# A change to a kernel

A Trainium2 kernel in raw Bass. Each change is traced through the code before it is run; then its result is given, and at the end why.

## The inputs

From the reference program:

~~~python
D_MODEL = 1024
BATCH = 1
SEQ = 256
DEPTH = 2
DEC_BATCH = 8
DEC_SEQ = 4
PAST_LEN = 1024
PAGE_SIZE = 128
N_HEADS_A = 8
HEAD_DIM_A = 64
MOBA_BLOCK = 256
MOBA_TOPK = 3
Q_CHUNK = 16
N_HEADS_R = 4
KEY_DIM_R = 128
VAL_DIM_R = 128
RET_CHUNK = 128
D_FF = 2816
EPS = 1e-6
NEG_INF = -1e30
W_A = N_HEADS_A * HEAD_DIM_A
W_RK = N_HEADS_R * KEY_DIM_R
W_RV = N_HEADS_R * VAL_DIM_R
SPLITS = (W_A, W_A, W_A, W_RK, W_RK, W_RV, W_RV, D_MODEL, D_MODEL)
D_IN = W_A * 3 + W_RK * 2 + W_RV * 2 + D_MODEL * 2
kernel_name = 'moba_retention_macaron_decode_step'
_drawn_inputs = setup_inputs
def setup_inputs(seed: int = 0) -> dict:
    key = jax.random.key(seed)
    ks = jax.random.split(key, 32)
    f32 = jnp.float32
    n_pages = PAST_LEN // PAGE_SIZE
    n_used = DEC_BATCH * n_pages
    n_pool = n_used + max(1, n_used // 4)
    def nrm(k, shape, scale):
        return jax.random.normal(k, shape, f32) * scale
    def gain(k, shape):
        return 1.0 + 0.05 * jax.random.normal(k, shape, f32)
    perm = jax.random.permutation(ks[5], n_pool).astype(jnp.int32)
    return {
        'x_prompt': nrm(ks[0], (BATCH, SEQ, D_MODEL), 1.0),
        'x_sample': nrm(ks[1], (DEC_BATCH, DEC_SEQ, D_MODEL), 1.0),
        'cache_k': nrm(ks[2], (DEPTH, n_pool, PAGE_SIZE, N_HEADS_A, HEAD_DIM_A), 1.0),
        'cache_v': nrm(ks[3], (DEPTH, n_pool, PAGE_SIZE, N_HEADS_A, HEAD_DIM_A), 1.0),
        'state_ret': nrm(ks[4], (DEPTH, DEC_BATCH, N_HEADS_R, KEY_DIM_R, VAL_DIM_R), 1.0),
        'page_table': perm[:n_used].reshape(DEC_BATCH, n_pages),
        'g_ffn1': gain(ks[6], (DEPTH, D_MODEL)),
        'w1_ffn1': nrm(ks[7], (DEPTH, D_MODEL, D_FF), D_MODEL ** -0.5),
        'w3_ffn1': nrm(ks[8], (DEPTH, D_MODEL, D_FF), D_MODEL ** -0.5),
        'w2_ffn1': nrm(ks[9], (DEPTH, D_FF, D_MODEL), D_FF ** -0.5),
        'g_mix': gain(ks[10], (DEPTH, D_MODEL)),
        'w_in': nrm(ks[11], (DEPTH, D_MODEL, D_IN), D_MODEL ** -0.5),
        'g_q': gain(ks[12], (DEPTH, HEAD_DIM_A)),
        'g_k': gain(ks[13], (DEPTH, HEAD_DIM_A)),
        'gn_gain': gain(ks[14], (DEPTH, W_RV)),
        'gn_bias': nrm(ks[15], (DEPTH, W_RV), 0.02),
        'w_pa': nrm(ks[16], (DEPTH, W_A, D_MODEL), W_A ** -0.5),
        'w_pr': nrm(ks[17], (DEPTH, W_RV, D_MODEL), W_RV ** -0.5),
        'w_o': nrm(ks[18], (DEPTH, D_MODEL, D_MODEL), D_MODEL ** -0.5),
        'g_ffn2': gain(ks[19], (DEPTH, D_MODEL)),
        'w1_ffn2': nrm(ks[20], (DEPTH, D_MODEL, D_FF), D_MODEL ** -0.5),
        'w3_ffn2': nrm(ks[21], (DEPTH, D_MODEL, D_FF), D_MODEL ** -0.5),
        'w2_ffn2': nrm(ks[22], (DEPTH, D_FF, D_MODEL), D_FF ** -0.5),
    }
def setup_inputs(seed=0):
    import zlib
    import numpy as np
    out = dict(_drawn_inputs(seed))
    spreads = {}
    factors = {'gn_bias': 6.427, 'g_q': 2.889}
    for name, (base, spread) in spreads.items():
        noise = np.random.default_rng([zlib.crc32(name.encode()), seed]).standard_normal(out[name].shape)
        drawn = base * np.exp(spread * noise) if base else spread * noise
        out[name] = __import__('jax').numpy.asarray(drawn.astype(out[name].dtype))
    for name, factor in factors.items():
        out[name] = (out[name] * factor).astype(out[name].dtype)
    return out
~~~

## The kernel

This version passes the check below. Parts that the changes do not touch are left out, as marked.

~~~python
from contextlib import ExitStack
import math
import numpy as np
import concourse.bass as bass
from concourse import mybir
F32 = mybir.dt.float32
F32R = mybir.dt.float32r
I32 = mybir.dt.int32
ALU = mybir.AluOpType
ACT = mybir.ActivationFunctionType
AX = mybir.AxisListType.X
ds = bass.ds
P = 128
D_MODEL, D_FF, DEPTH = 1024, 2816, 2
SEQ, DEC_BATCH, DEC_SEQ = 256, 8, 4
TS = DEC_BATCH * DEC_SEQ
T = SEQ + TS
PAST, PAGE, N_POOL = 1024, 128, 80
N_PAGES = PAST // PAGE
H_A, D_A = 8, 64
H_R, D_R = 4, 128
# ... lines 22 to 26 left out
CW = 2 * P
# ... lines 28 to 43 left out
    v = layer * SLABS + n
    return v % 4, v // 4
ZQ, ZK, ZV, ZQR, ZKR, ZVR, TOK, ZGR, ZGA, ZN = 0, 4, 8, 12, 16, 20, 24, 40, 44, 52
# ... lines 47 to 53 stand in the diff
    C_AT[_name] = (_at, _n)
    _at += _n
C_N = _at
GL = 3 * KC + 2 * H_R + 2
G_FFN1, G_MIX, G_FFN2, G_GN, G_GB, G_Q, G_K = 0, 8, 16, 24, 28, 32, 33
G_PARTS = ((G_FFN1, KC), (G_MIX, KC), (G_FFN2, KC), (G_GN, H_R), (G_GB, H_R), (G_Q, 1), (G_K, 1))
# ... lines 60 to 63 left out
def constants():
    c = {n: np.zeros((P, w), np.float64) for n, w in C_SHAPES}
    r = np.arange(P)
    c["ident"][:] = np.eye(P)
# ... lines 68 to 70 left out
    c["causal"][:, 0:P] = np.where(d <= 0, d, -1e32)
    d = np.arange(SEQ)[None, :] - (r[:, None] + P)
    c["causal"][:, P:] = np.where(d <= 0, d, -1e32)
    q, h, jb = r % 4, (r // 4) % H_A, r // 32
    s8 = np.array([8.0 * slope(x) for x in h])
    c["pastb"][:] = s8[:, None] * (r[None, :] - q[:, None])
    c["pageb"][:] = s8[:, None] * (P * np.arange(N_PAGES)[None, :] - PAST)
    for g in range(2):
        for t in range(TS):
            ok = (t // 4 == 4 * g + jb) & (t % 4 <= q)
            c["newb"][:, g * TS + t] = np.where(ok, s8 * (t % 4 - q), NEG)
    ks = D_R ** -0.5
    for hh in range(H_R):
        lg = log_decay(hh)
        d = np.arange(SEQ)[None, :] - r[:, None]
        m = np.where(d >= 0, np.exp(lg * np.maximum(d, 0)), 0.0) * ks
        c["decay"][:, hh * SEQ:(hh + 1) * SEQ] = m
        for t in range(2):
            c["kdecay"][:, t * H_R + hh] = np.exp(lg * (SEQ - 1.0 - (t * P + r))) * ks
        c["kdecay"][:, 2 * H_R + hh] = np.exp(lg * (DEC_SEQ - 1.0 - r % 4)) * ks
        i = np.arange(TS)
# ... lines 92 to 98 stand in the diff
    return slabs if slabs <= 2 else 2 * (slabs - 1)
class Signal:
    def __init__(self, sem, per_layer, credit=0, step=1):
        self.sem, self.per_layer, self.credit, self.step = sem, per_layer, credit, step
    def after(self, layer, n):
        return (layer * self.per_layer + (n + self.credit)) * self.step
def trunk(nc, x_prompt, x_sample, cache_k, cache_v, state_ret, page_table, g_ffn1, w1_ffn1, w3_ffn1, w2_ffn1,
# ... lines 106 to 108 left out
    with ctx:
        def sb(name, shape, dt=F32):
            return ctx.enter_context(nc.sbuf_tensor(name, shape, dt))
        def signal(name, per_layer=1, credit=0, step=1):
            return Signal(ctx.enter_context(nc.semaphore(name)), per_layer, credit, step)
# ... lines 114 to 143 left out
        v_tok = over("v_tok", [P, 3, 512], F32, TOK * chunk)
        kd_tok = over("kd_tok", [P, 3, 512], F32, TOK * chunk + 6144)
        vr_tok = over("vr_tok", [P, 3, 512], F32, TOK * chunk + 12288)
        oa_hi = over("oa_hi", [P, 4, T], F32R, ZQ * chunk)
        oa_lo = over("oa_lo", [P, 4, T], F32R, ZK * chunk)
        or_hi = over("or_hi", [P, 4, T], F32R, ZQR * chunk)
        or_lo = over("or_lo", [P, 4, T], F32R, ZKR * chunk)
# ... lines 151 to 153 left out
        k_tok = o_all[:, :, :, :].rearrange("p a c t -> p (a c t)")[:, 0:1536].rearrange("p (t n) -> p t n", t=3)
        oT, orT = o_all[:, 0], o_all[:, 1]
        wk = work[:, :, :].rearrange("p a n -> p (a n)")
        squares = wk[:, 0:KC * T].rearrange("p (c t) -> p c t", c=KC)
        pair_flat = pair_buf[:, :, :, :, :].rearrange("p a b c t -> p (a b c t)")
        qk_squares = pair_flat.rearrange("p (c t) -> p c t", c=8)
        squares_r = pair_flat[:, 0:4 * T].rearrange("p (c t) -> p c t", c=4)
        state_p = pair_flat[:, 4 * T:4 * T + 512].rearrange("p (h e) -> p h e", h=H_R)
# ... lines 162 to 174 stand in the diff
            at, n = C_AT[name]
            return const[:, at + lo:at + (n if hi is None else hi)]
        ident, ones, heads = cst("ident"), cst("ones"), cst("heads")
        ps = ctx.enter_context(nc.psum_tensor("ps", [P, 8, 512], F32))
# ... lines 179 to 202 left out
        tok_act = signal("tok_act", 3)
        tok_dve = signal("tok_dve", 1)
        kv_stored = signal("kv_stored", 4, 0, 16)
        state_loaded = [signal(f"state_loaded{s}", 2, 0, 16) for s in range(2)]
# ... lines 207 to 215 stand in the diff
        ret_dve = signal("ret_dve", H_R)
        gn_mean, gn_cen, gn_sq, gn_var, gn_ln, gn_rstd = (signal(n) for n in ("gn_mean", "gn_cen", "gn_sq", "gn_var", "gn_ln", "gn_rstd"))
        gr_silu, or_done, or_hi_done, or_lo_done = (signal(n) for n in ("gr_silu", "or_done", "or_hi_done", "or_lo_done"))
# ... lines 219 to 255 left out
        def _(sp):
# ... lines 257 to 265 left out
            for layer in range(DEPTH):
# ... lines 267 to 282 left out
                def load_state(h):
                    src = state_ret[ds(layer, 1), :, h, :, :].rearrange("l b d e -> d (l b) e")
                    sp.dma_start(state[:, h % 2], src).then_inc(state_loaded[h % 2].sem, 16)
                def store_state(h):
                    sp.wait_ge(ret_dve.sem, ret_dve.after(layer, h + 1))
                    sp.dma_start(state_sample[ds(layer, 1), :, h, :, :].rearrange("l b d e -> d (l b) e"),
                                 state[:, h % 2]).then_inc(state_stored[h % 2].sem, 16)
# ... lines 290 to 306 left out
                sp.wait_ge(ret_act.sem, ret_act.after(layer, H_R))
# ... lines 308 to 320 left out
        def _(pool):
# ... lines 322 to 324 left out
            for layer in range(DEPTH):
# ... lines 326 to 342 left out
                wait(tok_act, 1)
                pool.dma_start(k_prompt[ds(layer, 1), 0].rearrange("l (t p) h d -> p (l t) (h d)", p=P),
                               k_tok[:, 0:2, :]).then_inc(kv_stored.sem, 16)
                pool.dma_start(k_sample[ds(layer, 1)].rearrange("l b s h d -> (l b s) (h d)"),
                               k_tok[0:TS, 2, :]).then_inc(kv_stored.sem, 16)
                wait(tok_act, 2)
                pool.dma_start(v_prompt[ds(layer, 1), 0].rearrange("l (t p) h d -> p (l t) (h d)", p=P),
                               v_tok[:, 0:2, :]).then_inc(kv_stored.sem, 16)
                pool.dma_start(v_sample[ds(layer, 1)].rearrange("l b s h d -> (l b s) (h d)"),
                               v_tok[0:TS, 2, :]).then_inc(kv_stored.sem, 16)
# ... lines 353 to 359 left out
            pool.dma_start(y_sample.rearrange("b s d -> (b s) d"), stage[0:TS, 2, :]).then_inc(y_stored.sem, 16)
            pool.wait_ge(y_stored.sem, 32)
        @block.scalar
        def _(act):
# ... lines 364 to 373 left out
            for layer in range(DEPTH):
                def hi(q, k, chunks=KC):
# ... lines 376 to 378 left out
                    act.activation(w_hi[:, k % 2, 0:chunks * CW], raw[:, at, 0:chunks * CW], ACT.Copy).then_inc(hi_done.sem, 1)
# ... lines 380 to 396 left out
                def up_hi(f, i, buf):
                    act.wait_ge(up_prod.sem, up_prod.after(layer, f * UP_PAIRS + 1) + i)
                    act.activation(hid_hi[:, ds(i * 2, 2), :], hid_f[:, buf], ACT.Copy).then_inc(hid_hi_done.sem, 1)
# ... lines 400 to 452 left out
                def k_transposed(u, half):
                    if half == 0:
# ... lines 455 to 464 stand in the diff
                        cols = slice(256 * n, min(256 * n + 256, PAST + TS))
                        last = act.activation(S[:, g, cols], S[:, g, cols], ACT.Exp, bias=small[:, g, 8 + n:9 + n],
                                              scale=SCALE_A, accum_out=small[:, g, 16 + n:17 + n])
                    last.then_inc(sm_exp.sem, 1)
                def sample_transposed(g):
                    act.wait_ge(sm_tr.sem, sm_tr.after(layer, g + 1))
                    act.activation(probT[:, g].rearrange("p n r -> p (n r)").rearrange("p (a m) -> p a m", a=2),
                                   ps[:, 2:4, :], ACT.Copy).then_inc(sm_tr_act.sem, 1)
                def heads_out(g):
                    act.wait_ge(pv_tr.sem, pv_tr.after(layer, g + 1))
                    for half in range(2):
                        rows = slice(64 * half, 64 * half + 64)
                        src = ps[rows, 6, :].rearrange("p (c j h q) -> p c j h q", c=4, j=4, q=4)[:, :, :, half, :]
# ... lines 478 to 483 stand in the diff
                def ret_state_p(h):
                    act.wait_ge(ret_out.sem, ret_out.after(layer, h + 1))
                    act.activation(state_p[:, h, :], ps[:, 6, 0:P], ACT.Copy).then_inc(ret_act.sem, 1)
                for u in range(2 * N_PAGES):
                    k_transposed(u, 0)
                    if u % 2 == 0:
# ... lines 490 to 502 stand in the diff
                        hi_, tile = i % 4, i // 4
                        cols = slice(0, P) if tile == 0 else slice(P, 3 * P)
                        last = act.activation(prob_p[hb][:, hi_, cols], prob_p[hb][:, hi_, cols], ACT.Exp,
# ... lines 506 to 508 left out
                def prompt_transposed(hb):
# ... lines 510 to 512 left out
                    act.activation(probT_p[:, :, :].rearrange("p h k -> p (h k)")[:, 0:512], ps[:, 4, :], ACT.Copy).then_inc(pp_tr_act.sem, 1)
                def prompt_out(hb):
                    act.wait_ge(pp_out.sem, pp_out.after(layer, hb + 1))
                    act.activation(oT[:, 2 * hb:2 * hb + 2, 0:SEQ], ps[:, 2 + hb, :].rearrange("p (c t) -> p c t", c=2), ACT.Copy)\
# ... lines 517 to 520 left out
                hi_slab(ZIN + 15)
                sample_transposed(1)
                act.wait_ge(z_done.sem, z_done.after(layer, evicted(14)))
# ... lines 524 to 537 stand in the diff
                act.wait_ge(z_done.sem, z_done.after(layer, evicted(18)))
                act.activation(z[:, ZGA:ZGA + KC, :], z[:, ZGA:ZGA + KC, :], ACT.Sigmoid).then_inc(gates_done.sem, 1)
                prompt_exp(0)
# ... lines 541 to 545 left out
                act.activation(squares_r, ps[:, 2:6, 0:T], ACT.Ln, bias=eps_col, scale=1.0 / D_R).then_inc(gn_ln.sem, 1)
# ... lines 547 to 552 left out
                act.activation(or_hi[:, :, :], orT, ACT.Copy).then_inc(or_hi_done.sem, 1)
# ... lines 554 to 559 left out
                act.activation(oa_hi[:, :, :], oT, ACT.Copy).then_inc(oa_hi_done.sem, 1)
# ... lines 561 to 563 left out
                act.activation(z[:, ZV:ZV + 4, :], z[:, ZV:ZV + 4, :], ACT.Sigmoid)
                act.activation(z[:, ZVR:ZVR + 4, :], z[:, ZVR:ZVR + 4, :], ACT.Sigmoid).then_inc(gates_done.sem, 1)
                def merge_hi(i):
                    act.wait_ge(merged.sem, merged.after(layer, i + 1))
                    act.activation(mg_hi[:, 2 * i:2 * i + 2, :], hid_f[:, i % 2], ACT.Copy).then_inc(mg_hi_done.sem, 1)
# ... lines 569 to 591 left out
            for t in range(3):
                rows = P if t < 2 else TS
                act.activation(stage[0:rows, t, 0:512], ps[0:rows, 2 * t, :], ACT.Copy).then_inc(last_act.sem, 1)
        @block.tensor
        def _(pe):
# ... lines 597 to 601 left out
            for c in range(KC):
                for t in range(3):
                    rows = P if t < 2 else TS
# ... lines 605 to 609 left out
            pe.transpose(ps[:, 0, 0:DEPTH * GL], gain_rows[:, :], ident[0:DEPTH * GL, 0:DEPTH * GL]).then_inc(first_tr.sem, 1)
            pe.wait_ge(gains_done.sem, 1)
            for layer in range(DEPTH):
                def half_slab(q, n, t, bank, hi, lo, k0, chunks, start=True, stop=True):
                    if t == 0:
                        pe.wait_ge(split_done.sem, split_done.after(layer, n + 1) + q * 4)
                    for k in range(chunks):
                        cols = slice(k * CW + t * P, k * CW + t * P + P)
# ... lines 618 to 624 left out
                def slab_by_chunks(n, bank, hi, lo, ready, before):
                    pe.wait_ge(split_done.sem, split_done.after(layer, n + 1))
                    for k in range(KC):
                        if k % 2 == 0:
                            pe.wait_ge(ready.sem, ready.after(layer, before + k // 2 + 1))
                        for t in range(2):
                            cols = slice(k * CW + t * P, k * CW + t * P + P)
# ... lines 632 to 665 left out
                def quarter(m, t, part):
# ... lines 667 to 670 left out
                    for k in range(4 * part, 4 * part + 4):
                        cols = slice(k * CW + t * P, k * CW + t * P + P)
                        last = triple(ps[:, t, 0:T], w_hi[:, m % 2, cols], w_lo[:, slot(layer, ZIN + m)[0], cols],
# ... lines 674 to 681 left out
                def qk_sums(n):
                    pe.wait_ge(qk_sq.sem, qk_sq.after(layer, n + 1))
                    if n:
                        pe.wait_ge(qk_ln.sem, qk_ln.after(layer, n))
# ... lines 686 to 696 stand in the diff
                    pe.wait_ge(kt_act.sem, kt_act.after(layer, 2 * u + half))
                    pe.wait_ge(kt_dve.sem, kt_dve.after(layer, 2 * u + half))
                    for j in range(2):
                        for c in range(4):
                            last = pe.transpose(ps[:, 4 + j, c * P:(c + 1) * P], kv[:, u % 2, 2 * half + j, c * P:(c + 1) * P], ident)
# ... lines 702 to 723 left out
                for u in range(2 * N_PAGES):
# ... lines 725 to 730 left out
                    if u == 2:
                        pe.wait_ge(qk_done.sem, qk_done.after(layer, 2))
                        for g in range(2):
                            for c in range(4):
                                last = pe.matmul(ps[:, 7, g * TS:(g + 1) * TS], q_blocks[:, c, 4 * g:4 * g + 4, :].rearrange("p b n -> p (b n)"),
                                                 z[:, ZK + c, SEQ:T], start=c == 0, stop=c == 3)
# ... lines 737 to 755 stand in the diff
                        pe.wait_ge(tok_act.sem, tok_act.after(layer, 3))
                        pe.wait_ge(sc_read.sem, sc_read.after(layer, 16))
                    else:
                        pe.wait_ge(sm_tr_act.sem, sm_tr_act.after(layer, 1))
                        pe.wait_ge(sm_tr_dve.sem, sm_tr_dve.after(layer, 1))
                    for n in range(N_PAGES):
                        pe.transpose(ps[:, 2 + n // 4, (n % 4) * P:(n % 4 + 1) * P], S[:, g, n * P:(n + 1) * P], ident)
                    pe.transpose(ps[0:TS, 6, 0:P], S[:, g, PAST:PAST + TS], ident).then_inc(sm_tr.sem, 1)
                def value_unit(v):
                    g, n = v // 8, v % 8
                    if n == 0:
# ... lines 767 to 770 left out
                        pe.matmul(ps[:, 7, :], probT_new[:, g, :], v_tok[0:TS, 2, :], start=True, stop=False, skip_group_check=True)
                    for j in range(4):
                        if j % 2 == 0:
                            pe.wait_ge(kv_loaded[n % 2][j // 2].sem, kv_loaded[n % 2][j // 2].after(layer, 8 + v // 2 + 1))
                        rows = slice(32 * j, 32 * j + 32)
                        last = pe.matmul(ps[rows, 7, :], probT[:, g, n, rows], kv[:, n % 2, j, :],
# ... lines 777 to 779 left out
                def values_transposed(g):
# ... lines 781 to 783 left out
                    for c in range(4):
                        last = pe.transpose(ps[:, 6, c * (P - 8):c * (P - 8) + P], o_sample[:, c * P:(c + 1) * P], ident)
                    last.then_inc(pv_tr.sem, 1)
                def ret_inner(h):
                    if h:
                        pe.wait_ge(ret_in.sem, ret_in.after(layer, h))
                    else:
                        pe.wait_ge(sm_tr_act.sem, sm_tr_act.after(layer, 2))
                    kr, qr = z[:, ZKR + h, :], z[:, ZQR + h, :]
# ... lines 793 to 815 stand in the diff
                    else:
                        pe.wait_ge(sm_tr_dve.sem, sm_tr_dve.after(layer, 2))
# ... lines 818 to 825 stand in the diff
                def prompt_scores(hb):
                    if hb == 0:
                        pe.wait_ge(ret_dve.sem, ret_dve.after(layer, H_R))
                        pe.wait_ge(ret_act.sem, ret_act.after(layer, H_R))
# ... lines 830 to 832 left out
                    for i in (0, 2, 1, 3):
                        h = 4 * hb + i
                        rows = slice(64 * (h % 2), 64 * (h % 2) + 64)
                        q, k = z[rows, ZQ + h // 2, :], z[rows, ZK + h // 2, :]
# ... lines 837 to 842 left out
                        last = pe.matmul(far, q[:, P:SEQ], k[:, 0:SEQ], start=True, stop=True)
# ... lines 844 to 854 left out
                def prompt_out(hb):
                    pe.wait_ge(pp_tr_act.sem, pp_tr_act.after(layer, hb + 1))
                    pe.wait_ge(pp_tr_dve.sem, pp_tr_dve.after(layer, hb + 1))
                    for i in range(4):
                        h = 4 * hb + i
                        out = ps[64 * (i % 2):64 * (i % 2) + 64, 2 + hb, (i // 2) * SEQ:(i // 2 + 1) * SEQ]
                        cols = slice(h * D_A, (h + 1) * D_A)
                        pe.matmul(out[:, 0:P], v_tok[:, 0, cols], probT_p[:, i, 0:P], start=True, stop=True)
                        pe.matmul(out[:, P:SEQ], v_tok[:, 0, cols], probT_p[:, i, P:SEQ], start=True, stop=False)
                        last = pe.matmul(out[:, P:SEQ], v_tok[:, 1, cols], probT_p[:, i, SEQ:384], start=False, stop=True)
                    last.then_inc(pp_out.sem, 1)
                def group_mean():
                    pe.wait_ge(ret_o_read.sem, ret_o_read.after(layer, H_R))
                    pe.wait_ge(pp_biased.sem, pp_biased.after(layer, 1))
                    for h in range(H_R):
                        last = pe.matmul(ps[:, 2 + h, 0:T], ones, orT[:, h, :], start=True, stop=True)
                    last.then_inc(gn_mean.sem, 1)
                def group_var():
                    pe.wait_ge(gn_sq.sem, gn_sq.after(layer, 1))
                    for h in range(H_R):
# ... lines 875 to 886 left out
                value_unit(2)
                ret_inner(0)
# ... lines 889 to 894 stand in the diff
                ret_states(0)
# ... lines 896 to 901 stand in the diff
                quarter(15, 1, 1)
                ret_states(1)
                quarter(16, 0, 0)
# ... lines 905 to 916 stand in the diff
                value_unit(9)
                quarter(17, 1, 0)
# ... lines 919 to 973 left out
            for t in range(3):
                rows = P if t < 2 else TS
# ... lines 976 to 979 left out
        def _(dve):
# ... lines 981 to 1005 left out
            for layer in range(DEPTH):
# ... lines 1007 to 1018 left out
                def x_add(i, slab_n, bank, factor, last_of=None):
                    dve.wait_ge(slab_used.sem, slab_used.after(layer, slab_n + 1 if last_of is None else 0))
                    dve.scalar_tensor_tensor(xT[:, 2 * i:2 * i + 2, :], ps[:, bank:bank + 2, 0:T], factor,
                                             xT[:, 2 * i:2 * i + 2, :], ALU.mult, ALU.add).then_inc(x_done.sem, 1)
# ... lines 1023 to 1037 left out
                def up_gated(f, i, slabs, buf):
                    dve.wait_ge(rms_rstd.sem, rms_rstd.after(layer, 2 * f + 1))
                    dve.wait_ge(slab_used.sem, slab_used.after(layer, slabs + 1) + i * 2)
                    dve.tensor_tensor(silu[:, buf], ps[:, 4 * buf:4 * buf + 2, 0:T], rstd2, ALU.mult).then_inc(up_gate.sem, 1)
                def up_linear(f, i, slabs, buf):
                    dve.wait_ge(slab_used.sem, slab_used.after(layer, slabs + 2) + i * 2)
                    dve.tensor_tensor(hid_f[:, buf], ps[:, 4 * buf + 2:4 * buf + 4, 0:T], rstd2, ALU.mult).then_inc(up_read.sem, 1)
                def up_product(f, i, buf):
                    dve.wait_ge(silu_done.sem, silu_done.after(layer, f * UP_PAIRS + 1) + i)
                    dve.wait_ge(up_read.sem, up_read.after(layer, f * UP_PAIRS + 1) + i)
                    dve.tensor_tensor(hid_f[:, buf], silu[:, buf], hid_f[:, buf], ALU.mult).then_inc(up_prod.sem, 1)
# ... lines 1049 to 1094 left out
                def z_copy(m):
                    dve.wait_ge(slab_used.sem, slab_used.after(layer, ZIN + m + 1))
                    dve.tensor_tensor(z[:, 2 * m:2 * m + 2, :], ps[:, 2 * m:2 * m + 2, 0:T], rstd2, ALU.mult).then_inc(z_done.sem, 1)
                def z_half(m, t):
# ... lines 1099 to 1102 left out
                    dve.tensor_tensor(z[:, z_place(m) + t, :], ps[:, t, 0:T], rstd[:, :], ALU.mult).then_inc(z_done.sem, 1)
                def qk_norm(n, g):
                    dve.wait_ge(qk_rstd.sem, qk_rstd.after(layer, n + 1))
                    dve.scalar_tensor_tensor(z[:, 4 * n:4 * n + 4, :], z[:, 4 * n:4 * n + 4, :], gain[:, g:g + 1], qk_squares[:, 4 * n:4 * n + 4, :],
                                             ALU.mult, ALU.mult).then_inc(qk_done.sem, 1)
# ... lines 1108 to 1119 left out
                for c in range(4):
                    for half in range(2):
                        rows, col = slice(64 * half, 64 * half + 64), 8 * c + 4 * half
                        last = dve.tensor_copy(q_blocks[rows, c, :, col:col + 4],
                                               z[rows, ZQ + c, SEQ:T].rearrange("p (b q) -> p b q", b=8))
# ... lines 1125 to 1135 left out
                def scores_read(u):
                    g, n = u // 8, u % 8
                    dve.wait_ge(sc_done.sem, sc_done.after(layer, u + 1))
                    dve.scalar_tensor_tensor(S[:, g, n * P:(n + 1) * P], ps[:, 6, 0:P], cst("pageb", n, n + 1),
                                             cst("pastb"), ALU.add, ALU.add)
                    dve.tensor_reduce(page_sum[:, g, n:n + 1], ps[:, 6, 0:P], AX, ALU.add).then_inc(sc_read.sem, 1)
                def new_scores_read():
                    dve.wait_ge(new_scores.sem, new_scores.after(layer, 1))
                    dve.tensor_tensor(S[:, :, PAST:PAST + TS], ps[:, 7, 0:2 * TS].rearrange("p (g t) -> p g t", g=2),
                                      cst("newb").rearrange("p (g t) -> p g t", g=2), ALU.add).then_inc(new_read.sem, 1)
                kdecay = cst("kdecay").rearrange("p (t h) -> p t h", t=3)
# ... lines 1147 to 1153 stand in the diff
                    last.then_inc(tok_dve.sem, 1)
                def sample_bias(g):
                    dve.wait_ge(new_read.sem, new_read.after(layer, 1))
# ... lines 1157 to 1161 left out
                    link(dve.scalar_tensor_tensor(score, gate4, least, cst("rank"), ALU.is_equal, ALU.mult))
                    link(dve.tensor_reduce(sg[:, 37:38], score, AX, ALU.max))
                    dve.tensor_scalar(drop[:, 0:4], score, sg[:, 37:38], NEG, ALU.is_equal, ALU.mult)
                    dve.tensor_reduce(bmax[:, 0:4], S[:, g, 0:PAST].rearrange("p (b n) -> p b n", b=4), AX, ALU.max)
                    link(dve.tensor_reduce(bmax[:, 4:5], S[:, g, PAST:PAST + TS], AX, ALU.max))
                    link(dve.tensor_tensor(bmax[:, 0:4], bmax[:, 0:4], drop[:, 0:4], ALU.add))
                    link(dve.tensor_reduce(sg[:, 38:39], bmax, AX, ALU.max))
                    link(dve.tensor_scalar(sg[:, 39:40], sg[:, 38:39], -SCALE_A, None, ALU.mult))
                    dve.tensor_scalar(sg[:, 8:13], drop, sg[:, 39:40], None, ALU.add).then_inc(sm_bias.sem, 1)
                def sample_norm(g):
# ... lines 1172 to 1175 left out
                    dve.tensor_scalar(S[:, g, :], S[:, g, :], sg[:, 23:24], None, ALU.mult).then_inc(sm_norm.sem, 1)
                def sample_transposed(g):
                    dve.wait_ge(sm_tr.sem, sm_tr.after(layer, g + 1))
                    dve.tensor_copy(probT_new[:, g, :], ps[0:TS, 6, 0:P]).then_inc(sm_tr_dve.sem, 1)
# ... lines 1180 to 1195 left out
                def ret_operands(h):
# ... lines 1197 to 1199 left out
                    inn, inn_s = inner[h % 2], inner_s[h % 2]
                    decay = cst("decay", h * SEQ, (h + 1) * SEQ)
                    dve.tensor_tensor(inn[:, 0:SEQ], ps[:, 2, 0:SEQ], decay, ALU.mult)
# ... lines 1203 to 1213 stand in the diff
                    dve.scalar_tensor_tensor(st, st, math.exp(log_decay(h) * DEC_SEQ), ps[:, 4:6, :], ALU.mult, ALU.add)\
                       .then_inc(ret_dve.sem, 1)
                def values_out(g):
# ... lines 1217 to 1220 left out
                def prompt_bias(hb):
                    dve.wait_ge(pp_scores.sem, pp_scores.after(layer, hb + 1))
                    m = mx[:, 8 * hb:8 * hb + 8]
                    for i in range(4):
                        s8 = 8.0 * slope(4 * hb + i)
                        near, far = ps[:, 6, i * P:(i + 1) * P], ps[:, 4 + i % 2, i // 2 * SEQ:(i // 2 + 1) * SEQ]
                        dve.scalar_tensor_tensor(prob_p[hb][:, i, 0:P], cst("causal", 0, P), s8, near, ALU.mult, ALU.add)
                        last = dve.scalar_tensor_tensor(prob_p[hb][:, i, P:384], cst("causal", P), s8, far, ALU.mult, ALU.add)
# ... lines 1229 to 1232 left out
                    dve.tensor_scalar(m, m, -SCALE_A, None, ALU.mult).then_inc(pp_max.sem, 1)
                def prompt_norm(hb):
# ... lines 1235 to 1237 left out
                    dve.tensor_tensor(prob_p[hb][:, :, 0:P], prob_p[hb][:, :, 0:P], m[:, 0:4].unsqueeze(2).to_broadcast([P, 4, P]), ALU.mult)
                    dve.tensor_tensor(prob_p[hb][:, :, P:384], prob_p[hb][:, :, P:384], m[:, 4:8].unsqueeze(2).to_broadcast([P, 4, 2 * P]), ALU.mult)\
# ... lines 1240 to 1246 left out
                def group_center():
                    dve.wait_ge(gn_mean.sem, gn_mean.after(layer, 1))
                    dve.scalar_tensor_tensor(orT, ps[:, 2:6, 0:T], -1.0 / D_R, orT, ALU.mult, ALU.add).then_inc(gn_cen.sem, 1)
                def group_scale():
                    dve.wait_ge(gn_cen.sem, gn_cen.after(layer, 1))
                    dve.wait_ge(gn_rstd.sem, gn_rstd.after(layer, 1))
                    link(dve.tensor_tensor(orT, orT, squares_r, ALU.mult))
                    for h in range(H_R):
                        last = dve.tensor_scalar(orT[:, h, :], orT[:, h, :], gain[:, G_GN + h:G_GN + h + 1], gain[:, G_GB + h:G_GB + h + 1],
                                                 ALU.mult, ALU.add)
                    link(last)
                def group_gate():
                    dve.wait_ge(gr_silu.sem, gr_silu.after(layer, 1))
                    dve.tensor_tensor(orT, orT, z[:, ZGR:ZGR + 4, :], ALU.mult).then_inc(or_done.sem, 1)
# ... lines 1261 to 1272 left out
                lo_slab(ZIN + 14)
                sample_norm(1)
                z_half(13, 1)
# ... lines 1276 to 1301 stand in the diff
                prompt_bias(0)
                z_half(18, 0)
# ... lines 1304 to 1326 left out
                def merge(i):
# ... lines 1328 to 1337 left out
                    dve.tensor_tensor(hid_f[:, i % 2], z[:, a:a + 2, :], ps[:, bank + 2:bank + 4, 0:T], ALU.mult).then_inc(proj_read.sem, 1)
# ... lines 1339 to 1377 left out
            dve.scalar_tensor_tensor(xT[:, KC - 2:KC, :], ps[:, 6:8, 0:T], 0.5, xT[:, KC - 2:KC, :], ALU.mult, ALU.add).then_inc(x_done.sem, 1)
            dve.wait_ge(last_tr.sem, 1)
            for t in range(3):
                rows = P if t < 2 else TS
                dve.tensor_copy(stage[0:rows, t, 512:1024], ps[0:rows, 2 * t + 1, :]).then_inc(last_dve.sem, 1)
# ... lines 1383 to 1398 left out
~~~

## The check

Each version is built for the chip and then run in the instruction-level simulator with its race detector on. The run must end, and the outputs must be finite and agree with the reference within bounds. A version can fail by a data race, a semaphore race, a deadlock, NaN or inf, wrong values, a read of memory that it has not written, or a refusal by the build. The simulator fills memory that was never written with NaN and refuses most reads of bytes that still belong to an earlier tile.

## Change 1, to the kernel above

~~~diff
--- before.py
+++ after.py
@@ -47,7 +47,7 @@
 def z_place(m):
     return 2 * m if m < 12 else 2 * m + (ZGR - 24) if m < 18 else ZV + 2 * (m - 18) if m < 20 else ZVR + 2 * (m - 20)
 C_SHAPES = (("ident", 128), ("ones", 128), ("heads", 128), ("causal", 384), ("pastb", P), ("pageb", N_PAGES), ("newb", 2 * TS),
-            ("decay", H_R * SEQ), ("kdecay", 3 * H_R), ("qdecay", H_R * TS), ("batch", DEC_BATCH),
+            ("decay", H_R * SEQ), ("kdecay", 3 * H_R), ("qdecay", H_R * TS), ("batch", 2), ("pick", 2 * TS),
             ("rank", 4), ("sdecay", H_R * TS))
 C_AT, _at = {}, 0
 for _name, _n in C_SHAPES:
@@ -92,7 +92,10 @@
         c["qdecay"][:, hh * TS:(hh + 1) * TS] = np.exp(lg * (i % 4 + 1.0))[None, :]
         ok = (r[:, None] // 4 == i[None, :] // 4) & (i[None, :] % 4 >= r[:, None] % 4)
         c["sdecay"][:, hh * TS:(hh + 1) * TS] = np.where(ok, np.exp(lg * np.maximum(i[None, :] % 4 - r[:, None] % 4, 0)), 0) * ks
-    c["batch"][:] = (r[:, None] // 4) == np.arange(DEC_BATCH)[None, :]
+    c["batch"][:] = (r[:, None] % TS) // 4 == 2 * (r[:, None] // TS) + np.arange(2)[None, :]
+    for n in range(2):
+        t = np.arange(TS)[None, :]
+        c["pick"][:, n * TS:(n + 1) * TS] = (r[:, None] % TS == t) & (t // 4 == 2 * (r[:, None] // TS) + n)
     c["rank"][:] = np.arange(1, 5)[None, :]
     return np.concatenate([c[n] for n, _ in C_SHAPES], axis=1).astype(np.float32)
 def evicted(slabs):
@@ -162,13 +165,14 @@
         o_sample = pair_flat[:, 4 * T + 512:4 * T + 1024]
         inner = [pair_flat[:, n * 448:n * 448 + 384] for n in range(2)]
         inner_s = [pair_flat[0:TS, n * 448 + 384:n * 448 + 416] for n in range(2)]
+        read_s = pair_flat[:, 896:1152]
         q_dec = [pair_flat[:, n * 448 + 416:n * 448 + 448] for n in range(2)]
         S = attn_s[:, :].rearrange("p (g k) -> p g k", g=2)
         state = attn_s[:, 0:2048].rearrange("p (a b e) -> p a b e", a=2, b=8)
         kT = work[:, :, :].rearrange("p s (j n) -> p s j n", j=4)
         probT = wk[:, 0:2048].rearrange("p (g n r) -> p g n r", g=2, n=N_PAGES)
         probT_new = wk[0:TS, 2048:2304].rearrange("p (g r) -> p g r", g=2)
-        v_masked = wk[0:TS, 2304:3328].rearrange("p (b e) -> p b e", b=8)
+        v_masked = wk[:, 2304:3328].rearrange("p (h n e) -> p h n e", h=H_R, n=2)
         probT_p = wk[:, 2304:3840].rearrange("p (h k) -> p h k", h=4)
         prob_p = [over(f"prob_p{n}", [P, 4, 384], F32, (ZQR * chunk, TOK * chunk + 6144)[n]) for n in range(2)]
         def cst(name, lo=0, hi=None):
@@ -207,9 +211,11 @@
         state_stored = [signal(f"state_stored{s}", 2, 0, 16) for s in range(2)]
         state_p_stored = signal("state_p_stored", 1, 0, 16)
         inner_done = signal("inner_done", H_R)
+        ret_read = signal("ret_read", H_R)
+        ret_read_out = signal("ret_read_out", H_R)
         ret_in = signal("ret_in", H_R)
         ret_o = signal("ret_o", H_R)
-        ret_masked = signal("ret_masked", H_R)
+        ret_masked = signal("ret_masked")
         ret_o_read = signal("ret_o_read", H_R)
         ret_out = signal("ret_out", H_R)
         ret_act = signal("ret_act", H_R)
@@ -455,10 +461,10 @@
                         act.wait_ge(sc_done.sem, sc_done.after(layer, u - 1))
                     act.wait_ge(kv_used.sem, kv_used.after(layer, 2 * u + half + 1))
                     act.activation(kT[:, u % 2, 2 * half, :], ps[:, 4, :], ACT.Copy).then_inc(kt_act.sem, 1)
-                def token_rows(n, tr, tok):
+                def token_rows(rows, tr, tok):
                     act.wait_ge(tr_done.sem, tr_done.after(layer, tr))
                     act.activation(tok[:, 0:2, :], ps[:, 2:4, :], ACT.Copy)
-                    act.activation(tok[0:TS, 2, :], ps[0:TS, 7, :], ACT.Copy).then_inc(tok_act.sem, 1)
+                    act.activation(tok[0:rows, 2, :], ps[0:rows, 7, :], ACT.Copy).then_inc(tok_act.sem, 1)
                 def sample_exp(g):
                     act.wait_ge(sm_bias.sem, sm_bias.after(layer, g + 1))
                     for n in range(5):
@@ -478,6 +484,9 @@
                         last = act.activation(oT[rows, :, SEQ + 16 * g:SEQ + 16 * g + 16].rearrange("p c (j q) -> p c j q", j=4),
                                               src, ACT.Copy)
                     last.then_inc(pv_out.sem, 1)
+                def ret_state_read(h):
+                    act.wait_ge(ret_read.sem, ret_read.after(layer, h + 1))
+                    act.activation(read_s, ps[:, 3, 0:2 * P], ACT.Copy).then_inc(ret_read_out.sem, 1)
                 def ret_output(h):
                     act.wait_ge(ret_o.sem, ret_o.after(layer, h + 1))
                     act.activation(orT[:, h, :], ps[:, 3, 0:T], ACT.Copy).then_inc(ret_o_read.sem, 1)
@@ -490,13 +499,13 @@
                         hi_slab(ZIN + 6 + u // 2)
                     k_transposed(u, 1)
                     if u == 3:
-                        token_rows(0, 1, k_tok)
+                        token_rows(TS, 1, k_tok)
                     if u == 5:
-                        token_rows(1, 2, v_tok)
+                        token_rows(TS, 2, v_tok)
                     if u == 11:
                         sample_exp(0)
                     if u == 14:
-                        token_rows(2, 4, vr_tok)
+                        token_rows(P, 4, vr_tok)
                 def prompt_exp(hb):
                     act.wait_ge(pp_max.sem, pp_max.after(layer, hb + 1))
                     for i in range(8):
@@ -524,14 +533,18 @@
                 act.activation(z[:, ZGR:ZGR + 4, :], z[:, ZGR:ZGR + 4, :], ACT.Silu).then_inc(gr_silu.sem, 1)
                 hi_slab(ZIN + 16)
                 act.wait_ge(kv_stored.sem, kv_stored.after(layer, 4))
+                ret_state_read(0)
                 ret_output(0)
                 ret_state_p(0)
+                ret_state_read(1)
                 ret_output(1)
                 hi_slab(ZIN + 17)
                 ret_state_p(1)
+                ret_state_read(2)
                 ret_output(2)
                 hi_slab(ZIN + 18)
                 ret_state_p(2)
+                ret_state_read(3)
                 ret_output(3)
                 ret_state_p(3)
                 hi_slab(ZIN + 19)
@@ -686,11 +699,15 @@
                     for c in range(4):
                         last = pe.matmul(ps[:, 4 + c, 0:T], heads, qk_squares[:, 4 * n + c, :], start=True, stop=True)
                     last.then_inc(qk_sum.sem, 1)
-                def token_major(zc):
+                def token_major(zc, copies):
                     for c in range(4):
-                        for t in range(3):
-                            rows = P if t < 2 else TS
-                            last = pe.transpose(ps[0:rows, (2, 3, 7)[t], c * P:(c + 1) * P], z[:, zc + c, t * P:t * P + rows], ident)
+                        for t in range(2):
+                            pe.transpose(ps[:, 2 + t, c * P:(c + 1) * P], z[:, zc + c, t * P:(t + 1) * P], ident)
+                        if copies == 1:
+                            last = pe.transpose(ps[0:TS, 7, c * P:(c + 1) * P], z[:, zc + c, SEQ:T], ident)
+                        else:
+                            for j in range(copies):
+                                last = pe.matmul(ps[j * TS:(j + 1) * TS, 7, c * P:(c + 1) * P], z[:, zc + c, SEQ:T], ident, start=True, stop=True)
                     last.then_inc(tr_done.sem, 1)
                 def transposes(u, half):
                     pe.wait_ge(kv_loaded[u % 2][half].sem, kv_loaded[u % 2][half].after(layer, u // 2 + 1))
@@ -737,19 +754,19 @@
                         last.then_inc(new_scores.sem, 1)
                     if u == 3:
                         pe.wait_ge(new_read.sem, new_read.after(layer, 1))
-                        token_major(ZK)
+                        token_major(ZK, 1)
                     if u == 5:
                         pe.wait_ge(z_done.sem, z_done.after(layer, evicted(6)))
                         pe.wait_ge(tok_act.sem, tok_act.after(layer, 1))
-                        token_major(ZV)
+                        token_major(ZV, 1)
                     if u == 10:
                         pe.wait_ge(z_done.sem, z_done.after(layer, evicted(10)))
                         pe.wait_ge(tok_act.sem, tok_act.after(layer, 2))
-                        token_major(ZKR)
+                        token_major(ZKR, 4)
                     if u == 14:
                         pe.wait_ge(z_done.sem, z_done.after(layer, evicted(12)))
                         pe.wait_ge(tok_dve.sem, tok_dve.after(layer, 1))
-                        token_major(ZVR)
+                        token_major(ZVR, 4)
                 def transpose_probs(g):
                     pe.wait_ge(sm_norm.sem, sm_norm.after(layer, g + 1))
                     if g == 0:
@@ -793,23 +810,30 @@
                     pe.matmul(ps[:, 2, 0:256], kr[:, 0:P], qr[:, 0:SEQ], start=True, stop=True)
                     pe.matmul(ps[:, 2, 256:384], kr[:, P:SEQ], qr[:, P:SEQ], start=True, stop=True)
                     pe.matmul(ps[0:TS, 2, 384:384 + TS], kr[:, SEQ:T], qr[:, SEQ:T], start=True, stop=True).then_inc(inner_done.sem, 1)
-                def ret_outputs(h):
+                def ret_state_read(h):
                     pe.wait_ge(ret_in.sem, ret_in.after(layer, h + 1))
                     if h:
                         pe.wait_ge(ret_o_read.sem, ret_o_read.after(layer, h))
+                    pe.wait_ge(state_loaded[h % 2].sem, state_loaded[h % 2].after(layer, h // 2 + 1))
+                    for j in range(4):
+                        last = pe.matmul(ps[j * TS:(j + 1) * TS, 3, 0:2 * P], q_dec[h % 2], state[:, h % 2, 2 * j:2 * j + 2, :],
+                                         start=True, stop=True)
+                    last.then_inc(ret_read.sem, 1)
+                def ret_outputs(h):
+                    pe.wait_ge(ret_in.sem, ret_in.after(layer, h + 1))
+                    pe.wait_ge(ret_read_out.sem, ret_read_out.after(layer, h + 1))
                     cols = slice(h * D_R, (h + 1) * D_R)
-                    inn, inn_s, qd = inner[h % 2], inner_s[h % 2], q_dec[h % 2]
+                    inn, inn_s = inner[h % 2], inner_s[h % 2]
                     pe.matmul(ps[:, 3, 0:P], vr_tok[:, 0, cols], inn[:, 0:P], start=True, stop=True)
                     pe.matmul(ps[:, 3, P:SEQ], vr_tok[:, 0, cols], inn[:, P:SEQ], start=True, stop=False)
                     pe.matmul(ps[:, 3, P:SEQ], vr_tok[:, 1, cols], inn[:, SEQ:384], start=False, stop=True)
                     pe.matmul(ps[:, 3, SEQ:T], vr_tok[0:TS, 2, cols], inn_s, start=True, stop=True, skip_group_check=True)
-                    pe.wait_ge(state_loaded[h % 2].sem, state_loaded[h % 2].after(layer, h // 2 + 1))
-                    for b in range(DEC_BATCH):
-                        last = pe.matmul(ps[:, 3, SEQ + 4 * b:SEQ + 4 * b + 4], state[:, h % 2, b, :], qd[:, 4 * b:4 * b + 4],
+                    for n in range(2):
+                        last = pe.matmul(ps[:, 3, SEQ:T], read_s[:, n * P:(n + 1) * P], cst("pick", n * TS, (n + 1) * TS),
                                          start=False, stop=True, skip_group_check=True)
                     last.then_inc(ret_o.sem, 1)
                 def ret_states(h):
-                    pe.wait_ge(ret_masked.sem, ret_masked.after(layer, h + 1))
+                    pe.wait_ge(ret_masked.sem, ret_masked.after(layer, 1))
                     if h:
                         pe.wait_ge(ret_act.sem, ret_act.after(layer, h))
                         pe.wait_ge(ret_dve.sem, ret_dve.after(layer, h))
@@ -818,8 +842,9 @@
                     cols = slice(h * D_R, (h + 1) * D_R)
                     for t in range(2):
                         pe.matmul(ps[:, 6, 0:P], kd_tok[:, t, cols], vr_tok[:, t, cols], start=t == 0, stop=t == 1)
-                    for n in range(2):
-                        last = pe.matmul(ps[:, 4 + n, :], kd_tok[0:TS, 2, cols], v_masked[:, 4 * n:4 * n + 4, :], start=True, stop=True)
+                    for j in (0, 2, 1, 3):
+                        rows = slice(j * TS, (j + 1) * TS)
+                        last = pe.matmul(ps[:, 4 + j // 2, j % 2 * 256:(j % 2 + 1) * 256], kd_tok[rows, 2, cols], v_masked[rows, h, :, :], start=True, stop=True)
                     last.then_inc(ret_out.sem, 1)
                 def score_pieces(i):
                     return ps[:, 6, i * P:(i + 1) * P], ps[:, 4 + i % 2, i // 2 * SEQ:(i // 2 + 1) * SEQ]
@@ -889,6 +914,7 @@
                 quarter(14, 1, 0)
                 quarter(14, 1, 1)
                 value_unit(3)
+                ret_state_read(0)
                 ret_inner(1)
                 ret_outputs(0)
                 quarter(15, 0, 0)
@@ -896,6 +922,7 @@
                 value_unit(4)
                 quarter(15, 0, 1)
                 quarter(15, 1, 0)
+                ret_state_read(1)
                 ret_inner(2)
                 value_unit(5)
                 ret_outputs(1)
@@ -905,12 +932,14 @@
                 value_unit(6)
                 quarter(16, 0, 1)
                 quarter(16, 1, 0)
+                ret_state_read(2)
                 ret_inner(3)
                 value_unit(7)
                 ret_outputs(2)
                 quarter(16, 1, 1)
                 ret_states(2)
                 quarter(17, 0, 0)
+                ret_state_read(3)
                 value_unit(8)
                 quarter(17, 0, 1)
                 ret_outputs(3)
@@ -1147,7 +1176,7 @@
                 def key_rows():
                     dve.wait_ge(tr_done.sem, tr_done.after(layer, 3))
                     for t in range(3):
-                        rows = P if t < 2 else TS
+                        rows = P
                         last = dve.tensor_tensor(kd_tok[0:rows, t, :].rearrange("p (h d) -> p h d", h=H_R),
                                                  ps[0:rows, (2, 3, 7)[t], :].rearrange("p (h d) -> p h d", h=H_R),
                                                  kdecay[0:rows, t, :].unsqueeze(2).to_broadcast([rows, H_R, D_R]), ALU.mult)
@@ -1203,11 +1232,11 @@
                     dve.tensor_tensor(inn[:, SEQ:384], ps[:, 2, SEQ:384], decay[:, 0:P], ALU.mult)
                     dve.tensor_tensor(inn_s, ps[0:TS, 2, 384:384 + TS], cst("sdecay", h * TS, (h + 1) * TS)[0:TS, :], ALU.mult)
                     dve.tensor_tensor(q_dec[h % 2], z[:, ZQR + h, SEQ:T], cst("qdecay", h * TS, (h + 1) * TS), ALU.mult).then_inc(ret_in.sem, 1)
-                def ret_mask(h):
-                    if h:
-                        dve.wait_ge(ret_out.sem, ret_out.after(layer, h))
-                    dve.tensor_tensor(v_masked, vr_tok[0:TS, 2:3, h * D_R:(h + 1) * D_R].to_broadcast([TS, DEC_BATCH, D_R]),
-                                      cst("batch")[0:TS, :].unsqueeze(2).to_broadcast([TS, DEC_BATCH, D_R]), ALU.mult).then_inc(ret_masked.sem, 1)
+                def ret_mask():
+                    for n in range(2):
+                        last = dve.tensor_scalar(v_masked[:, :, n, :], vr_tok[:, 2, :].rearrange("p (h e) -> p h e", h=H_R),
+                                                 cst("batch", n, n + 1), None, ALU.mult)
+                    last.then_inc(ret_masked.sem, 1)
                 def ret_state(h):
                     dve.wait_ge(ret_out.sem, ret_out.after(layer, h + 1))
                     st = state[:, h % 2].rearrange("p b e -> p (b e)").rearrange("p (n m) -> p n m", n=2)
@@ -1276,26 +1305,23 @@
                 sample_transposed(1)
                 lo_slab(ZIN + 15)
                 z_half(14, 0)
-                ret_mask(0)
+                ret_mask()
                 ret_operands(0)
                 z_half(14, 1)
                 ret_operands(1)
                 lo_slab(ZIN + 16)
                 ret_state(0)
                 z_half(15, 0)
-                ret_mask(1)
                 ret_operands(2)
                 z_half(15, 1)
                 lo_slab(ZIN + 17)
                 ret_state(1)
-                ret_mask(2)
                 z_half(16, 0)
                 ret_operands(3)
                 values_out(0)
                 z_half(16, 1)
                 lo_slab(ZIN + 18)
                 ret_state(2)
-                ret_mask(3)
                 z_half(17, 0)
                 ret_state(3)
                 z_half(17, 1)
~~~

### Trace

1. Inventory, in diff order.
- `C_SHAPES`: "batch" goes from 8 to 2 columns, "pick" of 64 is new; `const` grows 58 fp32 (232 bytes) a partition.
- `constants()`: new fills of "batch" and "pick".
- Views: new `read_s = pair_flat[:, 896:1152]`; `v_masked` now covers 128 partitions of `wk[:, 2304:3328]`.
- Semaphores `ret_read` and `ret_read_out` are new; `ret_masked` counts 1 a layer.
- ACT: `token_rows` takes a row count; new `ret_state_read` copies bank 3 to `read_s`; four calls.
- PE: `token_major` takes `copies`, bank 7; new `ret_state_read` in bank 3; `ret_outputs` uses `read_s` and "pick"; `ret_states` uses row groups, banks 4 and 5; four calls.
- DVE: `key_rows` on 128 rows; `ret_mask` once a layer; three calls removed.

2. Constants. Row r holds token r%32 in group j = r//32. "batch" n is 1 where (r%32)//4 == 2j+n. Row 0: n=0 gives 1. Row 70 (j=2, token 6, batch 1): wants 4 or 5, both 0. Row 127 (j=3, token 31, batch 7): n=1 gives 1. "pick" n, column t, is 1 only at r%32 == t with t//4 == 2j+n; each t has exactly one (j, n). Fills and names agree, and `cst("pick", n * TS, (n + 1) * TS)` is 32 columns. Growth is 232 bytes; the total cannot be formed from the printed lines.

3. Does `read_s` overlap a live view? `inner`, `inner_s` and `q_dec` end at 448+448 = 896. `state_p` starts at 4*288 = 1152. So 896:1152 lies between. `qk_squares` (2304 columns) covers it, but its last reader is DVE `qk_norm`; ACT writes `read_s` after `ret_read`, which PE raises after `ret_in`, raised by a later DVE instruction. `squares_r` covers it later, behind `group_mean`, which follows `ret_outputs(3)` on PE. Free in between.

4. `token_major(ZKR, 4)`. Matmul with lhsT `z[:, zc + c, SEQ:T]` (128x32) and `ident` gives a 32x128 transpose at partitions 0, 32, 64, 96 of bank 7. `value_unit` already writes bank 7 at `rows = slice(32 * j, 32 * j + 32)`. Each start clears bits only, in its own quadrant, and nothing accumulates, so the four c writes keep their data. Is bank 7 free on the three new quadrants? u=10 waits `tok_act` 2 (ACT read of V), u=14 waits `tok_dve` 1 (DVE read of K), and `transpose_probs(0)` waits `tok_act` 3 before the later values. Each overwrite has its wait.

5. Who writes rows 32..127 of `kd_tok[:, 2]` and `vr_tok[:, 2]`? `key_rows` now uses `rows = P` on `ps[0:128, 7]`; `kdecay` at 2*H_R+hh is filled for every row by r%4. ACT calls `token_rows(P, 4, vr_tok)`. Views hold 3*512*4 = 6144 bytes on 128 partitions, spaced 6144, filling z chunks 24..39 that `z_place` skips. `prob_p[1]` shares the `kd_tok` bytes, but `prompt_scores(0)` waits `ret_dve` 4 first. Written before read.

6. `ret_mask()` runs after DVE `sample_transposed(1)`, which waits `sm_tr` 2. PE reached that past `tok_act` 3 and past all score reads of `kT[:, 1]`, whose columns 2048..4095 contain 2304..3327. So vr rows are present and the kT bytes are dead on all partitions. `tensor_scalar` with a [P,1] scalar and None is a form the kernel uses already. All four heads are made at once (4*2*128 = 1024 columns), so the removed `ret_out` wait has no overwrite left to protect. `probT_p` lands there only after `prompt_scores(0)`. PE waits `ret_masked` at layer*1+1: 1, then 2; increments match.

7. `ret_state_read` on PE. h=0: bank 3 was last read by ACT `sample_transposed(1)`; `ret_inner(0)` waited `sm_tr_act` 2. h≥1 waits `ret_o_read` h. Output row 32j+t, column (n,e) is the token query times state of batch 2j+n: 256 columns, within the bank; the four column tiles lie in separate quadrants. State is overwritten by `ret_state(h)` only after `ret_out` h+1, from a later PE matmul; the Trainium skill says matmuls complete in program order. `q_dec[0]` for h=2 is rewritten around `ret_inner(2)`, later than `ret_state_read(0)`; the wait at the top of `ret_operands` is left out.

8. `read_s` reuse. ACT h=1 writes after `ret_output(0)` waited `ret_o` 1, raised by the last PE reader. PE `ret_outputs(h)` waits `ret_read_out` h+1 before touching bank 3, so the ACT read is finished. The two pick matmuls add into 256:288, whose bits the K=32 matmul has just set across all quadrants; the sum picks one row per t. Values agree with the old form.

9. Deadlock? PE: read(0), inner(1), outputs(0), states(0), read(1), inner(2), outputs(1), states(1), read(2), inner(3), outputs(2), states(2), read(3), outputs(3). ACT: read(0), output(0), state_p(0), read(1), output(1), hi 17, state_p(1), read(2), output(2), hi 18, state_p(2), read(3), output(3). Each ACT wait is met by an earlier PE item and the reverse. read(3) needs `ret_in` 4: DVE `ret_operands(3)` follows `z_half(16, 0)`, whose quarters precede on PE. `state_loaded` for h=2 needs store 0, which needs `ret_dve` 1, from states(0). The wait moved ahead of `value_unit(7)` and, for h=3, `value_unit(8)`; SP's order of state loads among others is left out. From printed lines no cycle forms.

10. `ret_states`: lhsT `kd_tok[rows, 2, cols]` and `v_masked[rows, h]` both start at 32j, a legal row tile including 96. Bank 4 takes j=0,1 (batches 0..3), bank 5 j=2,3, matching `ps[:, 4:6, :]`. Could row tiles collide? The Trainium skill's PSUM page says different row tiles must not write one bank at the same time. Order (0,2,1,3) separates same-bank writers by one matmul, yet j=0 and j=1 share bank 4 with no wait, so on silicon overlap is possible. `prompt_scores` likewise writes bank 6 from row halves 0 and 64 in order (0,2,1,3), in a version that passes the check, with the lines between left out. That weakens but does not erase this concern.

11. Weighing: arithmetic, aliases, counts and orders close. The riskiest new access is the reuse of bank 3 and `read_s`, closed by `pe.wait_ge(ret_read_out.sem, ret_read_out.after(layer, h + 1))` and ACT's `ret_o` wait. The remaining doubts are the row tiles sharing banks 4 and 5, and SP's hidden load order. The forecast is a pass.

Verdict before the run: it passes the check (chance of passing: 76 in 100).

### Result

The version failed with a data race.

~~~text
PsumBankConflict: PSUM bank conflict (core 0): PE WRITE(ps) and the earlier PE WRITE(ps) both use PSUM bank 4, partitions 0-31, and nothing orders them: the earlier instruction is PE instruction #2999 and engine PE is only synchronized with PE instructions through #2975. PSUM collision: two Tensor Engine matmuls from different row tiles (stationary operands at SBUF partitions 0 and 32, tiling mode 32x128) write the same PSUM bank quadrant (partitions 0-127 and 0-127) without ordering. The PE array runs different row tiles of one tiling mode concurrently; on trn2 this is NRT error 1004 (PSUM_COLLISION) at 4 or more fp32 columns per matmul and silently wrong sums at 1-2 columns.
Prior Instruction I-8229 :  PE Matmult out=[dt.float32@ps_set+2048:[[4096, 128], [1, 256]]] in=[dt.float32@work_set+2304:[[4096, 32], [1, 256]], dt.float32@kd_tok_52_set+1024:[[1536, 32], [1, 128]]] start_tensor_calc=True stop_tensor_calc=True tile_size=(32, 128) tile_position=(0, 0) 
Current Instruction I-8231 :  PE Matmult out=[dt.float32@ps_set+2304:[[4096, 128], [1, 256]]] in=[dt.float32@work_set+133376:[[4096, 32], [1, 256]], dt.float32@kd_tok_52_set+50176:[[1536, 32], [1, 128]]] start_tensor_calc=True stop_tensor_calc=True tile_size=(32, 128) tile_position=(32, 0) 
~~~

## Trying a fix

Step 10 found it: the j=0 and j=1 matmuls of `ret_states(0)` are I-8229 and I-8231, on row tiles 0 and 32 of bank 4. Bank 5's j=2 and j=3 share the slip. PE must wait for the first pair before the second.

~~~diff
--- before.py
+++ after.py
@@ -217,4 +217,5 @@
         ret_o = signal("ret_o", H_R)
         ret_masked = signal("ret_masked")
+        ret_half = signal("ret_half", H_R)
         ret_o_read = signal("ret_o_read", H_R)
         ret_out = signal("ret_out", H_R)
@@ -844,4 +845,7 @@
                         pe.matmul(ps[:, 6, 0:P], kd_tok[:, t, cols], vr_tok[:, t, cols], start=t == 0, stop=t == 1)
                     for j in (0, 2, 1, 3):
+                        if j == 1:
+                            last.then_inc(ret_half.sem, 1)
+                            pe.wait_ge(ret_half.sem, ret_half.after(layer, h + 1))
                         rows = slice(j * TS, (j + 1) * TS)
                         last = pe.matmul(ps[:, 4 + j // 2, j % 2 * 256:(j % 2 + 1) * 256], kd_tok[rows, 2, cols], v_masked[rows, h, :, :], start=True, stop=True)
~~~

The j=2 matmul raises `ret_half` and PE waits for it before j=1; matmuls complete in order, so banks 4 and 5 are both quiet. Counts run 1 to 4, then 5 to 8. The wait depends only on earlier PE work, so it closes no cycle. One more semaphore is the small cost. The existing `ret_dve` wait covers the next head. Left-out waits around later heads remain the main risk, so a pass is likely. Chance of passing: 86 in 100.

The patched version passed the check.

The patched version passed, so `ret_half` orders both pairs. It cures the fault: j=1 and j=3 start after j=0 and j=2 have completed. It gives up the overlap between the two pairs, with a little more order than each bank alone needs, since j=1 also waits for j=2; the four row groups and the single `ret_mask()` stay. The patched version was not run on a chip.

## Why change 1 failed

The rule is in the message and on the PSUM page of the Trainium skill: two different row tiles must not write one bank and quadrant at once, and software has to order them. Disjoint columns do not help. Before the change these products used only rows `0:TS`, a single row tile. On a chip the two writes could collide: at 256 columns the page gives error 1004.

The trace in hindsight. Step 10 went wrong in its weighing. It found the exact pair, cited the right rule, then let `prompt_scores` weaken it. It took the passing code as a sign that the pattern is tolerated, without being able to see what orders it there.

The printed `far` placement, `ps[:, 4 + i % 2, ...]`, argues the other way: with row halves chosen by `h % 2`, each half gets its own bank. The `near` pieces do share bank 6; what protects them is not printed, so they could not serve as evidence.

The changed lines sufficed: `rows = slice(j * TS, (j + 1) * TS)`, bank `4 + j // 2`, and no wait between j = 0 and j = 1. Step 10 noted that one matmul lies between them and rightly did not count it as a wait, since it orders nothing.

Step 7's program-order completion is sound for its own use, but it does not keep row tiles from writing at the same time. Following step 10, step 11 ranked a certain fault as a doubt. It also named the reuse of bank 3 and `read_s` the riskiest new access; that access was ordered, and banks 4 and 5 were not. The patched version passed with that reuse unchanged.

To carry over. When matmuls are split over stationary row tiles, list the PSUM bank and quadrants that each tile writes. Two different row tiles of one tiling mode on one bank and quadrant need a completion wait or an explicit drain between them, even with disjoint columns and another matmul in between.
